# A change to a kernel

A Trainium2 kernel in Tile. Each change is traced through the code before it is run; then its result is given, and at the end why.

## The inputs

From the reference program:

~~~python
D_MODEL = 1024
BATCH = 1
SEQ = 128
DEPTH = 1
DEC_BATCH = 1
DEC_SEQ = 1024
PAST_LEN = 128
GRID_W = 64
GLA_HEADS = 4
GLA_DK = D_MODEL // 16
GLA_DV = D_MODEL // 8
GLA_LOWRANK = 16
GLA_GATE_NORM = 16.0
HGRN_HEADS = 4
HGRN_EXPAND = D_MODEL // 8
HGRN_DV = D_MODEL // 8
GLA_KW = GLA_HEADS * GLA_DK
GLA_VW = GLA_HEADS * GLA_DV
HGRN_KW = HGRN_HEADS * HGRN_EXPAND
HGRN_VW = HGRN_HEADS * HGRN_DV
IN_SIZES = (GLA_KW, GLA_KW, GLA_VW, GLA_VW, 2 * GLA_LOWRANK, HGRN_KW, 2 * HGRN_KW, HGRN_VW, HGRN_VW)
IN_WIDTH = GLA_KW * 2 + GLA_VW * 2 + 2 * GLA_LOWRANK + HGRN_KW * 3 + HGRN_VW * 2
FFN_HIDDEN = ((8 * D_MODEL // 3 + 127) // 128) * 128
CONV_W = 3
CHUNK = 16
EPS = 1e-6
kernel_name = 'hybrid_gla_hgrn2_diffusion_step'
_drawn_inputs = setup_inputs
def setup_inputs(seed: int = 0) -> dict:
    key = jax.random.key(seed)
    ks = jax.random.split(key, 24)
    n = lambda i, shape: jax.random.normal(ks[i], shape, jnp.float32)
    return {
        'x_prompt': n(0, (BATCH, SEQ, D_MODEL)),
        'x_sample': n(1, (DEC_BATCH, DEC_SEQ, D_MODEL)),
        'state_gla': 0.5 * n(2, (DEC_BATCH, DEPTH, 2, GLA_HEADS, GLA_DK, GLA_DV)),
        'state_hgrn': 0.5 * n(3, (DEC_BATCH, DEPTH, 2, HGRN_HEADS, HGRN_EXPAND, HGRN_DV)),
        'c': n(4, (DEC_BATCH, D_MODEL)),
        'c_ctx': n(5, (D_MODEL,)),
        'w_ada': 0.5 * D_MODEL ** -0.5 * n(6, (DEPTH, D_MODEL, 6 * D_MODEL)),
        'b_ada': 0.02 * n(7, (DEPTH, 6 * D_MODEL)),
        'norm1': 1.0 + 0.02 * n(8, (DEPTH, D_MODEL)),
        'norm2': 1.0 + 0.02 * n(9, (DEPTH, D_MODEL)),
        'w_in': D_MODEL ** -0.5 * n(10, (DEPTH, D_MODEL, IN_WIDTH)),
        'w_gla_up': GLA_LOWRANK ** -0.5 * n(11, (DEPTH, 2, GLA_LOWRANK, GLA_KW)),
        'b_gla': 0.1 * n(12, (DEPTH, 2, GLA_KW)),
        'hgrn_lb': 0.5 * n(13, (DEPTH + 1, 2, HGRN_KW)),
        'gla_norm': 1.0 + 0.02 * n(14, (DEPTH, GLA_DV)),
        'hgrn_norm': 1.0 + 0.02 * n(15, (DEPTH, HGRN_DV)),
        'w_out': D_MODEL ** -0.5 * n(16, (DEPTH, D_MODEL, D_MODEL)),
        'w_ffn_up': D_MODEL ** -0.5 * n(17, (DEPTH, D_MODEL, 2 * FFN_HIDDEN)),
        'ffn_conv': (CONV_W * CONV_W) ** -0.5 * n(18, (DEPTH, CONV_W, CONV_W, 2 * FFN_HIDDEN)),
        'b_ffn_conv': 0.02 * n(19, (DEPTH, 2 * FFN_HIDDEN)),
        'w_ffn_down': FFN_HIDDEN ** -0.5 * n(20, (DEPTH, FFN_HIDDEN, D_MODEL)),
        'final_norm': 1.0 + 0.02 * n(21, (D_MODEL,)),
    }
def setup_inputs(seed=0):
    import zlib
    import numpy as np
    out = dict(_drawn_inputs(seed))
    spreads = {}
    factors = {'state_gla': 8.0,
     'state_hgrn': 7.513,
     'norm2': 8.0,
     'gla_norm': 8.0,
     'hgrn_norm': 8.0,
     'b_ffn_conv': 8.0,
     'final_norm': 2.749}
    for name, (base, spread) in spreads.items():
        noise = np.random.default_rng([zlib.crc32(name.encode()), seed]).standard_normal(out[name].shape)
        drawn = base * np.exp(spread * noise) if base else spread * noise
        out[name] = __import__('jax').numpy.asarray(drawn.astype(out[name].dtype))
    for name, factor in factors.items():
        out[name] = (out[name] * factor).astype(out[name].dtype)
    return out
~~~

## The kernel

This version passes the check below. Parts that the changes do not touch are left out, as marked.

~~~python
from contextlib import ExitStack, nullcontext
from itertools import chain
import concourse.bass as bass
import concourse.tile as tile
from concourse import mybir
from concourse._compat import with_exitstack
F32 = mybir.dt.float32
F32R = mybir.dt.float32r
BF16 = mybir.dt.bfloat16
U8 = mybir.dt.uint8
AF = mybir.ActivationFunctionType
ALU = mybir.AluOpType
PSUM = bass.MemoryType.PSUM
DRAM = bass.MemoryType.DRAM
P = 128
D = 1024
NS = 1024
NT = 1152
NTILE = 9
KT = 8
BL = 384
# ... lines 22 to 40 left out
def kernel_body(ctx: ExitStack, tc: tile.TileContext, ins, outs, stop=None):
    nc = tc.nc
    y_prompt, y_sample, new_gla, new_hgrn = outs
    def pool(stack, name, bufs, space=None, side=None):
        kw = {} if space is None else {"space": space}
        if side is not None:
            kw["side"] = side
        return stack.enter_context(tc.tile_pool(name=name, bufs=bufs, reuse_waits="tile", **kw))
    mm = nc.tensor.matmul
# ... lines 50 to 52 left out
    def split_lo(eng, out, full, hi):
        return eng.tensor_tensor(out, full, hi.bitcast(F32), op=ALU.subtract)
# ... lines 55 to 67 left out
    scr_merged = [[dram.tile([P, 2, 2, BL], F32, name=f"scr_m{p}_{b}") for b in range(3)] for p in range(4)]
# ... lines 69 to 79 left out
    slots = {"w": [wpa], "raw": [rawp], "n": 0, "fixed": None, "raws": [], "hold": False, "held": []}
# ... lines 81 to 83 left out
    def next_raw():
        slots["raws"].append(slots["raws"].pop(0))
        return slots["raws"][-1]
    def load_w(srcs, shape, eng):
        if slots["fixed"]:
            raw = next_raw()
            hi, lo = slots["fixed"].pop(0)
            slots["fixed"].append((hi, lo))
        else:
            wp = turn("w")
            raw = turn("raw").tile([P] + shape, F32, name="raw", tag="raw")
            hi = wp["h"].tile([P] + shape, F32R, name="wh", tag="wh")
            lo = wp["l"].tile([P] + shape, F32R, name="wl", tag="wl")
        if isinstance(srcs, (list, tuple)):
            n = shape[-1] // len(srcs)
            for i, src in enumerate(srcs):
# ... lines 100 to 102 left out
        def split():
            nc.scalar.activation(hi, raw, AF.Copy)
            split_lo(eng, lo, raw, hi)
        if slots["hold"]:
            slots["held"].append(split)
        else:
            split()
        return hi, lo
    def split_w_out(f):
        for i, t in enumerate(load_w(w_out[f * P : (f + 1) * P, :], [D], nc.gpsimd)):
            nc.gpsimd.dma_start(scr_wo[f][:, i, :], t.bitcast(F32))
    def reload_w_out(f):
        slots["n"] += 1
        wp = turn("w")
        hi = wp["h"].tile([P, D], F32R, name="wh", tag="wh")
        lo = wp["l"].tile([P, D], F32R, name="wl", tag="wl")
        for i, t in enumerate((hi, lo)):
            nc.sync.dma_start(t.bitcast(F32), scr_wo[f][:, i, :])
        return hi, lo
    def w_cols(wap, c, eng):
        return load_w(wap[:, c : c + P].rearrange("(k p) c -> p k c", p=P), [KT, P], eng)
    def w_rows(wap, r, eng):
        return load_w(wap[r * P : (r + 1) * P, :], [D], eng)
    def w_wide(wap, cs, eng):
        n = 2 * P // len(cs)
        return [
            load_w(
                [wap[i * 512 : (i + 1) * 512, c : c + n].rearrange("(k p) c -> p k c", p=P) for c in cs],
                [4, 2 * P],
                eng,
            )
            for i in range(2)
        ]
    w_in = ins["w_in"][0]
    w_out = ins["w_out"][0]
    w_up = ins["w_ffn_up"][0]
# ... lines 139 to 146 stand in the diff
    def seq_w_out(*fs):
        for f in fs:
            stored.add(len(seq))
# ... lines 150 to 156 stand in the diff
            seq_cols(1024 + (2 * tau + i) * P)
        for c in (2080, 2592, 1568):
            seq_cols(c + tau * P)
        if tau == 0:
            seq_wide(3104)
        seq_w_out(2 * tau, 2 * tau + 1)
    seq_cols(3616)
    for c in (2080, 2592, 1568):
        seq_cols(c + 2 * P)
    seq_wide(3104 + 2 * P)
    seq_w_out(4, 5)
    seq_cols(3616 + P)
    for c in (2080, 2592, 1568):
        seq_cols(c + 3 * P)
    seq_w_out(6, 7)
    seq_cols(3616 + 2 * P)
    def held_cols():
        slots["hold"] = True
        w = w_cols(w_in, 3616 + 3 * P, nc.gpsimd)
        slots["hold"] = False
        return w
    seq.append((1, held_cols))
    n_in = len(seq)
    for f in (0, 1, 2, 7):
        seq.append((1, lambda f=f: reload_w_out(f)))
    seq.append((1, lambda: reload_w_out(0)))
    n_out = len(seq)
    lo_t, hi_t, lo_f, hi_f = slice(0, 512), slice(512, NS), slice(0, 512), slice(512, D)
    def row(c, fs):
        return w_down[c * P : (c + 1) * P, fs]
    PRODUCTS = {
        1: lambda j: (scr_g[2 * j][:, lo_t], row(2 * j, lo_f)),
        2: lambda j: (scr_g[2 * j + 1][:, lo_t], row(2 * j + 1, lo_f)),
# ... lines 190 to 198 left out
    def seq_product(p):
        for j in range(NPAIR):
            seq.append((1, lambda j=j: load_pair(p, j)))
    for p in (1, 2, 6):
        seq_product(p)
    seq.append((0, lambda: split_prompt()))
    for f in range(NHID):
        seq.append((1, lambda f=f: w_rows(w_down, f, nc.vector)))
    for p in (7, 5, 4, 3):
        seq_product(p)
    pos = {"used": 0, "issued": 0, "got": [], "end": n_in + 3, "slots": 3}
    def prefetch_w(limit=99):
        slots = 0
        k = pos["used"]
        while k < pos["end"] and slots + seq[k][0] <= min(limit, pos["slots"]):
            slots += seq[k][0]
            if k >= pos["issued"]:
                pos["got"].append(seq[k][1]())
                pos["issued"] = k + 1
            k += 1
    def next_w():
        prefetch_w()
        while pos["used"] in stored:
            pos["used"] += 1
            prefetch_w()
        pos["used"] += 1
        return pos["got"][pos["used"] - 1]
    def next_ws(n):
        prefetch_w()
        pos["used"] += n
        return pos["got"][pos["used"] - n : pos["used"]]
    es_ps1 = ExitStack()
    ps_mm = pool(es_ps1, "ps_mm", 2, PSUM)
    ps_lv = pool(es_ps1, "ps_lv", 2, PSUM)
    ps_x = pool(es_ps1, "ps_x", 1, PSUM)
    ps_o = pool(es_ps1, "ps_o", 2, PSUM)
    ps_a = pool(es_ps1, "ps_a", 1, PSUM)
    es_h = ExitStack()
    hp = pool(es_h, "h1", 48, side="right")
    es1 = ExitStack()
    pjp = pool(es1, "pj", 13)
    es0 = ExitStack()
# ... lines 241 to 247 stand in the diff
    nc.sync.dma_start(ident, ins["ident"])
    modr = {}
    def load_bias(gi, g):
        nc.vector.memset(modr[g], 0.0)
        t = modr[g][:, :]
        pitch = list(t.ap[0])[0]
        for v in range(2):
            dst = bass.AP(t.tensor, t.offset + v * pitch, [[32 * pitch, 4], [1, 512]])
            nc.scalar.dma_start(dst, ins["b_ada"][0, gi * 2048 : (gi + 1) * 2048].rearrange("(j n) -> j n", j=4))
    csil = rowp.tile([16, P], F32, name="csil")
    nc.scalar.activation(csil, crow, AF.Sigmoid)
    nc.vector.tensor_tensor(csil, csil, crow, op=ALU.mult)
    cT = mixc.tile([P, KT, 32], F32, name="cT")
    nc.vector.memset(cT, 0.0)
    pt = ps_x.tile([P, 512], F32, name="x", tag="x")
    nc.tensor.transpose(pt[:, 0:16], csil, ident[0:16, 0:16])
    nc.vector.tensor_copy(cT[:, :, 0:2], pt[:, 0:16].rearrange("p (v k) -> p k v", v=2))
    def ada_cols(g, js, dst):
        pt = ps_x.tile([P, 4, P], F32, name="x", tag="x")
        for q in range(4):
            nc.tensor.transpose(pt[:, q, :], modr[g][:, q * P : (q + 1) * P], ident)
        for jj, j in enumerate(js):
            nc.vector.tensor_copy(dst[:, 4 * jj : 4 * jj + 4, :], pt[:, :, 32 * j : 32 * j + 2])
    vrow = rowp.tile([P, P], F32, name="vrow")
    nc.vector.memset(vrow, 0.0)
    r = 0
    col = {}
    for nm, ap, n in (
        ("norm1", ins["norm1"].rearrange("o (k p) -> (o k) p", p=P), 8),
        ("norm2", ins["norm2"].rearrange("o (k p) -> (o k) p", p=P), 8),
        ("b_gla", ins["b_gla"].rearrange("o d (k p) -> (o d k) p", p=P), 4),
        ("lb", ins["hgrn_lb"].rearrange("l d (k p) -> (l d k) p", p=P), 16),
        ("gla_norm", ins["gla_norm"], 1),
        ("hgrn_norm", ins["hgrn_norm"], 1),
        ("conv_b", ins["b_ffn_conv"].rearrange("o (k p) -> (o k) p", p=P), 44),
    ):
        nc.scalar.dma_start(vrow[r : r + n, :], ap)
        col[nm] = r
        r += n
    vcol = const.tile([P, P], F32, name="vcol")
    x_in = {}
    begun = {}
    def chain_on(key, fn):
        with tc.issue_after(begun[key].ins) if key in begun else nullcontext():
            begun[key] = fn()
        return begun[key]
    def load_x(t):
        x_in[t] = (xp if t > 5 else wap_).tile([P, D], F32, name="xt", tag="xt" if t > 5 else "wa")
        chain_on("sp", lambda: nc.sync.dma_start(x_in[t], x_src(t)))
    def load_weight(n):
        def fn():
            prefetch_w(n)
            return anchor["load"]
        chain_on("sp", fn)
    def pmm(*args, **kw):
        return chain_on("pe", lambda: mm(*args, skip_group_check=True, **kw))
    def pturn(out, in_, by):
        return chain_on("pe", lambda: nc.tensor.transpose(out, in_, by))
    def rstd_of(sq_pool, x, tag, junk=None):
        if junk is None:
            junk = sq_pool.tile([P, D], BF16, name="junk", tag="junk" + tag, bufs=1)
        st = sq_pool.tile([P, 2], F32, name="st", tag="st" + tag, bufs=4)
        nc.scalar.activation(junk, x, AF.Square, accum_out=st[:, 0:1])
        nc.vector.tensor_scalar(st[:, 0:1], st[:, 0:1], 1.0 / D, EPS, op0=ALU.mult, op1=ALU.add)
        anchor["pow"] = nc.gpsimd.tensor_tensor(st[:, 1:2], st[:, 0:1], mhalf[:, 0:1], op=ALU.pow)
        return st
# ... lines 314 to 321 stand in the diff
        t = modA[i][:, :]
# ... lines 323 to 329 stand in the diff
    for j in range(2):
        nc.vector.tensor_tensor(
            sel[:, 2 * j : 2 * j + 2], ident[:, 32 * j : 32 * j + 2], ident[:, 64 + 32 * j : 66 + 32 * j], op=ALU.add
        )
    pt = ps_x.tile([P, 512], F32, name="x", tag="x")
    pturn(pt[:, 0:P], vrow, ident)
    nc.vector.tensor_copy(vcol, pt[:, 0:P])
    pieces_of = {}
    def load_piece(i, kt):
        wa = pieces_of[i, kt] = wap_.tile([P, 2, 512], F32, name="wa", tag="wa")
# ... lines 340 to 357 stand in the diff
        nc.vector.tensor_copy(b1[i], pt[:, :, 0:2])
        for v in range(2):
            nc.vector.scalar_tensor_tensor(
                s1[i][:, :, v],
                pt[:, :, 2 + v],
                one_c[:, 0:1],
                vcol[:, col["norm1"] + 4 * i : col["norm1"] + 4 * i + 4],
                op0=ALU.add,
                op1=ALU.mult,
            )
    lbt = mixc.tile([P, 4, 8], F32, name="lbt")
    l0 = vcol[:, col["lb"] : col["lb"] + 8]
    l1 = vcol[:, col["lb"] + 8 : col["lb"] + 16]
    nc.vector.tensor_tensor(lbt[:, 0, :], l0, l1, op=ALU.max)
    nc.vector.tensor_tensor(lbt[:, 1, :], l0, lbt[:, 0, :], op=ALU.subtract)
    nc.vector.tensor_tensor(lbt[:, 2, :], l1, lbt[:, 0, :], op=ALU.subtract)
    nc.scalar.activation(lbt[:, 1:3, :], lbt[:, 1:3, :], AF.Exp)
    nc.vector.tensor_tensor(lbt[:, 3, :], lbt[:, 1, :], lbt[:, 2, :], op=ALU.add)
    nc.vector.reciprocal(lbt[:, 3, :], lbt[:, 3, :])
    lb_c = mixc.tile([P, 8], F32, name="lb_c")
    om_c = mixc.tile([P, 8], F32, name="om_c")
    nc.vector.tensor_tensor(lb_c, lbt[:, 1, :], lbt[:, 3, :], op=ALU.mult)
    nc.vector.tensor_tensor(om_c, lbt[:, 2, :], lbt[:, 3, :], op=ALU.mult)
    h1h = [[hp.tile([P, BL], F32R, name=f"h1h{k}", tag="h") for _ in range(3)] for k in range(KT)]
    h1l = [[hp.tile([P, BL], F32R, name=f"h1l{k}", tag="h") for _ in range(3)] for k in range(KT)]
    def new_pj(nm):
        return pjp.tile([P, BL], F32, name=nm, tag="pj")
    def evac(ps, nm, scale=1.0):
        t = new_pj(nm)
        nc.scalar.activation(t, ps, AF.Copy, scale=scale)
        return t
    first_q, first_k = {}, {}
    wlr = rowp.tile([P, KT, 32], F32, name="wlr")
    turned_x, kept_t, lr_sum = {}, {}, {}
    def turn_x(g, kt):
        pool_, tag = ((ps_o, "o"), (ps_lv, "lv"))[kt % 2]
        pt = turned_x[g, kt] = pool_.tile([P, BL], F32, name="x", tag=tag)
        for i in range(3):
            pturn(pt[:, i * P : (i + 1) * P], x_in[3 * g + i][:, kt * P : (kt + 1) * P], ident)
    kept_x = {}
    def keep_x(g, kt, act=False):
# ... lines 399 to 406 stand in the diff
        if act:
            nc.scalar.activation(dst, turned_x[g, kt], AF.Copy)
        else:
            nc.vector.tensor_copy(dst, turned_x[g, kt])
        turned_x[g, kt] = dst
    def modulate(g, kt, act, lo_eng):
        src = turned_x[g, kt]
        t = kept_t[g, kt] = tp.tile([P, BL], F32, name="tt", tag="tt")
        for c0, c1, v in [(0, BL, 1)] if g < 2 else [(0, 2 * P, 1), (2 * P, BL, 0)]:
            s_, b_ = s1[kt // 4][:, kt % 4, v : v + 1], b1[kt // 4][:, kt % 4, v : v + 1]
            if act:
                nc.scalar.activation(t[:, c0:c1], src[:, c0:c1], AF.Identity, scale=s_, bias=b_)
            else:
                nc.vector.tensor_scalar(t[:, c0:c1], src[:, c0:c1], s_, b_, op0=ALU.mult, op1=ALU.add)
# ... lines 421 to 538 stand in the diff
    mraw = wap_.tile([P, 7, P], F32, name="mraw", tag="wa")
    chain_on("sp", lambda: nc.sync.dma_start(mraw, ins["masks"]))
    with tc.issue_after(begun["lo"].ins):
        nc.vector.tensor_copy(masks, mraw)
        for j in range(0, P, LB):
            nc.vector.tensor_copy(low_masks[j : j + LB], mraw[j : j + LB, 0:NLOW, j : j + LB])
    es0.close()
    s2 = const.tile([P, KT, 2], F32, name="s2")
    b2 = const.tile([P, KT, 2], F32, name="b2")
    gate1, conv_c, last_head, w_late, again = {}, [], [], {}, {}
    vp = pool(es1, "v", 4)
    fbp = pool(es1, "fb", 2)
    kp = pool(es1, "k", 2)
    ktp = pool(es1, "kt", 2)
    mp = pool(es1, "m15", 3)
    stp = pool(es1, "stt", 23)
    qp = pool(es1, "q", 5)
    sp = pool(es1, "s", 8)
    op_ = pool(es1, "on", 3)
    sm = pool(es1, "small", 4)
    BN = [slice(b * BL, (b + 1) * BL) for b in range(3)]
    ORDER = (2, 1, 0)
    T_ORDER = (6, 7, 8, 3, 4, 5, 0, 1, 2)
    def proj_d_steps(w, b, done):
        hi, lo = w
        ps = ps_mm.tile([P, BL], F32, name="mm", tag="mm")
        n = 0
        for kt in range(KT):
            for a, h in ((hi, h1h), (hi, h1l), (lo, h1h)):
                anchor["fill"] = mm(ps, a[:, kt, :], h[kt][b], start=(n == 0), stop=(n == 23))
                n += 1
            if kt == KT - 1:
                done(ps)
            yield 3 * BL
    def proj_t_steps(w, t, done):
        ps = ps_mm.tile([P, 2 * P], F32, name="mm", tag="mm")
        ts_ = slice(t % 3 * P, (t % 3 + 1) * P)
        n = 0
        for kt in range(KT):
            hi, lo = w[kt // 4]
            for h, a in ((h1h, hi), (h1h, lo), (h1l, hi)):
                anchor["fill"] = mm(
# ... lines 581 to 583 left out
            if kt == KT - 1:
                done(ps)
            yield 3 * 2 * P
    def cols_steps(into, nm, scale=1.0):
        w = next_w()
        for b in ORDER:
            def done(ps, b=b):
                into[b] = evac(ps, nm, scale)
            yield from proj_d_steps(w, b, done)
    def v_steps(into):
        w = next_w()
        vs = [vp.tile([P, NTILE, P], F32, name="v", tag="v") for _ in range(2)]
        into.extend(vs)
# ... lines 597 to 601 left out
    def g_steps(into, norm_col):
        w = next_w()
        for b in range(3):
            def done(ps, b=b):
# ... lines 606 to 611 left out
                into[b] = g
            yield from proj_d_steps(w, b, done)
    D_COLS, V_COLS = 9 * KT * BL, 3 * NTILE * KT * 2 * P
# ... lines 615 to 617 left out
    for n in range(6):
# ... lines 619 to 621 left out
        u.tau = n
        u.heads = [(0, 64), (64, P)] if u.gla else [(0, P)]
        u.q, u.k, u.f, u.bb = {}, {}, {}, {}
        u.v, u.g = [], [{} for _ in u.heads]
        u.tot, u.res, u.stf, u.stb = {}, {}, {}, {}
        groups.append(u)
# ... lines 628 to 631 left out
    def fill_steps():
        early = []
        for f in range(2):
            early.append(qp.tile([P, 2, BL], F32R, name="me", tag="Q"))
# ... lines 636 to 639 left out
        conv_c.append(late.tile([P, 396], F32, name="convc"))
# ... lines 641 to 660 left out
        ws = dict(enumerate(pos["got"][pos["used"] : pos["used"] + 2]))
# ... lines 662 to 669 left out
        ms.append(load_merged(0, 3))
# ... lines 671 to 681 left out
        for b in range(2):
            if b == 1:
                ms = [load_merged(b, p) for p in range(4)]
            for i in range(3):
# ... lines 686 to 688 left out
                ts_ = slice(i * P, (i + 1) * P)
                pss = {}
                for half, f in FIRST if t == 0 else [(half, f) for half in range(2) for f in range(7)]:
                    cs = slice(half * 512, (half + 1) * 512)
                    if f == 0:
                        pss[half] = ps_mm.tile([P, 512], F32, name="mm", tag="mm")
                    ps = pss[half]
                    for n, (a, wi) in enumerate(((0, 0), (0, 1), (1, 0))):
                        lhs = early[f][:, a, ts_] if b == 0 and f < 2 else ms[f // 2][:, f % 2, a, ts_]
                        anchor["fill"] = mm(ps, lhs, ws[f][wi][:, cs], start=(f + n == 0), stop=(f == 6 and n == 2))
# ... lines 699 to 723 left out
    def part_cols(into, nm, scale=1.0):
        parts.append((cols_steps, (into, nm, scale), D_COLS))
    def part_v(into):
        parts.append((v_steps, (into,), V_COLS))
    def part_g(n):
        u = groups[n]
        for i in range(len(u.heads)):
            parts.append((g_steps, (u.g[i], col["gla_norm" if u.gla else "hgrn_norm"]), D_COLS))
# ... lines 732 to 734 left out
    for n in range(2, 6):
        part_g(n - 2)
        m = groups[n]
        for into, nm in ((m.f, "fj"), (m.bb, "bj"), (m.q, "qj")):
            part_cols(into, nm)
# ... lines 740 to 744 left out
    parts.append((fill_steps, (), FILL_COLS))
    def all_steps():
        for fn, args, _ in parts:
# ... lines 748 to 750 left out
    def start_group(u):
        if u.gla:
            u.wup = wupp.tile([P, 2, P], F32, name="wup4", tag="wup")
            nc.sync.dma_start(u.wup, ins["w_gla_up_pad"][u.tau])
            src = [
                ins["state_gla"][0, 0, d, 2 * u.tau : 2 * u.tau + 2].rearrange("h k v -> (h k) v") for d in range(2)
            ]
            u.new = lambda d: new_gla[0, 0, d, 2 * u.tau : 2 * u.tau + 2].rearrange("h k v -> (h k) v")
# ... lines 759 to 764 left out
    def gates(u, b):
        fb = fbp.tile([P, 2, BL], F32, name="fb", tag="fb")
        k = kp.tile([P, 2, BL], F32, name="k", tag="k")
        if u.gla:
# ... lines 769 to 771 left out
            for d in range(2):
                ps = ps_o.tile([P, BL], F32, name="o", tag="o")
                mm(ps, u.wup[:, d, :], lrs, start=True, stop=True)
                bc = vcol[:, col["b_gla"] + 2 * d + u.tau : col["b_gla"] + 2 * d + u.tau + 1]
                first = nc.scalar.activation(k[:, d, :], ps, AF.Abs, bias=bc)
                pss.append(ps)
                bcs.append(bc)
            with tc.issue_after(first.ins), after("sigmoid"):
# ... lines 780 to 804 left out
    def levels(u, b, fb, k, k0):
        q = u.q[b]
        Q = qp.tile([P, 2, BL], F32, name="Q", tag="Q")
        Qf_, kf_, ff_ = flat(Q), flat(k), flat(fb)
        nc.vector.tensor_tensor(Q, fb, q.unsqueeze(1).to_broadcast([P, 2, BL]), op=ALU.mult)
        S = [sp.tile([P, 3, P], F32, name="S", tag="S") for _ in u.heads]
# ... lines 811 to 843 left out
        def burst(*parts):
            widths = [LB << max(lev - NLOW, 0) for lev, _, _ in parts]
            pss = [ps_lv.tile([P, 3 * sum(widths)], F32, name="lv", tag="lv") for _ in u.heads]
            strips, at = [], 0
            for w in widths:
                strips.append([ps[:, at : at + 3 * w].rearrange("p (i n) -> p i n", i=3) for ps in pss])
                at += 3 * w
            last = anchor.get("paced")
            with tc.high_priority(offset=BURST_AHEAD):
                for (lev, keys, src), got in zip(parts[::-1], strips[::-1]):
                    for i in range(3):
                        for j in range(P // LB):
                            js = slice(j * LB, (j + 1) * LB)
                            for ps, (r0, r1) in zip(got, u.heads):
                                with tc.issue_after(last.ins) if last is not None else nullcontext():
                                    last = mm(
# ... lines 860 to 867 left out
        def keep(lev, strip):
            for S_, SL_, ps in zip(S, SL, strip):
# ... lines 870 to 880 left out
        (diag, s0), last = burst((-1, k0, q), (0, k_0, Q))
        for SL_, ps in zip(SL, diag):
# ... lines 883 to 886 left out
        for lev in (1, 3, 5):
# ... lines 888 to 895 left out
            if lev == 3:
                for S_, SL_ in zip(S, SL):
# ... lines 898 to 905 left out
    def state_steps(u, b, k):
        tl = u.tot[b]
        for i in (2, 1, 0):
# ... lines 909 to 915 left out
            kts = ktp.tile([P, 2, P], F32, name="kt", tag="kt")
            d0, d1 = need[0], need[-1] + 1
            nc.scalar.activation(kts[:, d0:d1, :], pk[:, d0:d1, :], AF.Copy)
            yield "product", 0
            for d in need:
                for v, (r0, r1) in zip(u.v, u.heads):
                    anchor["mm"] = mm(pu[r0:r1, d, :], kts[:, d, r0:r1], v[:, c, :], start=True, stop=True, skip_group_check=True)
# ... lines 923 to 946 left out
    def out_first(u, i, b):
        r0, r1 = u.heads[i]
        S, Q = u.res[b][0][i], u.res[b][1]
        po = ps_o.tile([P, 3, P], F32, name="o", tag="o")
        for j in range(3):
            c = 3 * b + j
            o = po[:, j, :]
            cs = slice(j * P, (j + 1) * P)
            anchor["mm"] = mm(o, S[:, j, :], u.v[i][:, c, :], start=True, stop=(c == 8))
            if c < 8:
                mm(o, Q[r0:r1, 1, cs], u.stf[c][r0:r1, :], start=False, stop=False)
                anchor["mm"] = mm(o, Q[r0:r1, 0, cs], u.stb[c][r0:r1, :], start=False, stop=True)
        return out_norm(u, po)
    def out_norm(u, po):
        on = (pjp if u is groups[5] else op_).tile([P, 3, P], F32, name="on", tag="pj" if u is groups[5] else "on")
# ... lines 962 to 969 left out
    def out_inter(u, b):
        Q = u.res[b][1]
        pos_ = [ps_o.tile([P, 3, P], F32, name="o", tag="o") for _ in u.heads]
        for j in range(2 if b == 2 else 3):
            c = 3 * b + j
            for d, st in ((1, u.stf[c]), (0, u.stb[c])):
                for po, (r0, r1) in zip(pos_, u.heads):
                    anchor["mm"] = mm(
# ... lines 978 to 985 left out
    def out_scores(u, b, pos_):
        for S_, v, po in zip(u.res[b][0], u.v, pos_):
            for j in range(3):
                anchor["mm"] = mm(
# ... lines 990 to 993 left out
    def out_second(u, i, b, on):
# ... lines 995 to 1010 left out
        f = 2 * u.tau + i if u.gla else 4 + u.hd
        for j, part in enumerate((hi, lo)):
            nc.gpsimd.dma_start(scr_merged[f // 2][b][:, f % 2, j, :], part.bitcast(F32))
        merged_done.add((f, b))
    def out_steps(u):
        if u.gla:
            for b, (first, second) in enumerate(((7, 9), (10, 12), (15, 17)) if u.tau == 0 else ((9, 11), (12, 14), (15, 17))):
                yield "half", first
                pos_ = out_inter(u, b)
                yield "full", first
                ons = out_scores(u, b, pos_)
                for i, on in enumerate(ons):
# ... lines 1023 to 1025 left out
        before = None
# ... lines 1027 to 1039 left out
        def step(self, kind, slot=99):
# ... lines 1041 to 1047 left out
    ada_todo = [(g, kt, half) for g in "BC" for kt in range(KT) for half in range(2)]
    ada_ps = {}
    ada_open = []
    def ada_load(spare=False):
        if ada_todo:
            g, kt, half = ada_todo.pop(0)
# ... lines 1054 to 1057 left out
                piece = rawp.tile([P, 4, 256], F32, name="raw", tag="raw")
# ... lines 1059 to 1061 left out
            ada_open.append((g, kt, half, piece))
    def ada_product():
        if not ada_open:
            return
        g, kt, half, piece = ada_open.pop(0)
        if kt == 0 and half == 0:
            ada_ps[g] = ps_a.tile([P, 512], F32, name="ada", tag="ada")
        for j in range(4):
            mm(
                ada_ps[g][32 * j : 32 * j + 32, half * 256 : (half + 1) * 256],
                cT[:, kt, :],
                piece[:, j, :],
                start=(kt == 0 and half == 0),
                stop=(kt == KT - 1 and half == 1),
                skip_group_check=True,
            )
        if kt == KT - 1 and half == 1:
# ... lines 1079 to 1082 left out
    def drain(it):
        for _ in it:
# ... lines 1085 to 1096 left out
    for n, u in enumerate(groups):
# ... lines 1098 to 1102 left out
        if n == 5:
            anchor.pop("paced")
        for bi, b in enumerate(ORDER):
            fb, k, k0 = ready
            lv = levels(u, b, fb, k, k0)
            for slot in range(8):
                at = 8 * bi + slot
                last = anchor["mm"] = next(lv)
# ... lines 1111 to 1124 left out
                for part in range(2):
                    with tc.issue_after(last.ins):
                        if part == 0:
                            states.step("keys")
                            if n == 5:
                                while slots["held"]:
                                    slots["held"].pop(0)()
# ... lines 1132 to 1135 left out
                    stream(goal, None if n == bi == 0 else anchor["mm"] if n == 5 else last)
                    if n < 5 and slot % 2 == 0 and part == 1:
                        anchor["paced"] = anchor["fill"]
            drain(lv)
# ... lines 1140 to 1144 left out
    for it in (states, outs_):
        while it.next is not None:
            it.step(it.next[0])
            tail += 1
            stream(GOALS[6] + REST_COLS * tail / 13, anchor["mm"])
# ... lines 1150 to 1154 left out
    def run(eng, fn):
        if ran.get("free"):
            return fn()
        with tc.issue_after(ran[eng].ins) if eng in ran else nullcontext():
            ran[eng] = fn()
    UP0 = ("11", "12", "21", "22", "s1", "s2", "s4", "s3")
    def prepare_up():
# ... lines 1162 to 1172 left out
        def split(nm, place, keep):
# ... lines 1174 to 1177 left out
            for i, t in enumerate((hi, lo)):
# ... lines 1179 to 1228 left out
    def gate_bc(t, js, v):
        for half, j in enumerate(js):
            pt = ps_p.tile([P, 512], F32, name="x", tag="x")
            rr = 32 * j + v
            run("pe", lambda: mm(pt, ident[:, rr : rr + 1].to_broadcast([P, P]), modr["B"], start=True, stop=True))
# ... lines 1234 to 1243 left out
    pieces = (slice(0, 256), slice(256, 512))
    tmp = {i: accs[i][:, 0:1024].rearrange("p (k n) -> p k n", k=4) for i in accs}
    tt = nc.vector.tensor_tensor
# ... lines 1247 to 1265 left out
    def load_mh(t):
        mh = mhs_[t] = mhq.tile([P, 7, 2, P], F32R, name="mh", tag=f"mh{t % 2}")
        cs = slice((t - 6) * P, (t - 5) * P)
# ... lines 1269 to 1306 left out
    def turn2(k2):
        pt = turned[2, k2] = ps_p.tile([P, 2, 256], F32, name="x", tag="x")
        def fn():
            for h in range(2):
                kt = 2 * k2 + h
# ... lines 1312 to 1330 left out
    def head7(t):
        us[t] = ps_u.tile([P, D], F32, name="u", tag="u")
        ts_ = slice(t % 3 * P, (t % 3 + 1) * P)
        def fn():
            for n, (a, wi) in enumerate(((0, 0), (0, 1), (1, 0))):
                for cs in (slice(0, 512), slice(512, D)):
                    last = mm(
# ... lines 1338 to 1342 left out
    def heads(t, n0, n1):
        if n0 == 0:
            us[t] = ps_u.tile([P, D], F32, name="u", tag="u")
        def product(at):
            f = HEADS[t][at]
            for n, (a, wi) in enumerate(((0, 0), (0, 1), (1, 0))):
                lhs = last_head[2][:, a, (t - 6) * P : (t - 5) * P] if f == 7 else mhs_[t][:, f, a, :]
                for cs in (slice(0, 512), slice(512, D)):
                    last = mm(
# ... lines 1352 to 1354 left out
        for at in range(n0, n1):
# ... lines 1356 to 1389 left out
    for kt in range(0, KT, 2):
# ... lines 1391 to 1413 left out
    for kt in range(0, KT, 2):
# ... lines 1415 to 1443 left out
    for nm, fs in (("b22", (3, 4)), ("t2", (5, 6))):
        for x, f in zip("hl", fs):
# ... lines 1446 to 1488 left out
    wup = pool(ctx, "wup", 1)
# ... lines 1490 to 1499 left out
    HB["l"]["p"] = h2t.tile([P, KT, P], F32R, name="pl")
    gs = {}
    def next_slots(now, before22):
        for x in range(4):
            r2, r1 = [now["s1"], before22], [now["s4"], now["21"]]
            new = dict(zip(("21", "22"), r2 if x % 2 == 0 else r2[::-1]))
            new.update(zip(("11", "12"), r1 if x < 2 else r1[::-1]))
# ... lines 1507 to 1511 left out
    def last_pairs(plan):
        u = plan[-1]
        free = (set(range(9)) - set(u.values())).pop()
# ... lines 1515 to 1522 left out
    SLOT = plan_slots([dict(zip(("21", "22", "11", "12", "s1", "s4", "s2", "s3"), (6, 7, 4, 0, 3, 8, 2, 5)))])
# ... lines 1524 to 1537 left out
    def split_parts(c, names):
# ... lines 1539 to 1541 left out
        first = {"11": 0, "12": 0, "21": 2, "22": 2, "s1": 0, "s4": 1, "s2": 1, "s3": 3}[names[0]]
        raw = flat(t[:, first : first + len(ss)])
# ... lines 1544 to 1547 left out
        return lambda: nc.scalar.activation(hi, raw, AF.Copy), lambda eng: split_lo(eng, lo, raw, hi)
    def split_slots(c, names, eng):
        hi, lo = split_parts(c, names)
        hi()
        return lo(eng)
    def weight_sums(c, eng):
        r = {nm: at(c, nm) for nm in SLOT[c]}
        eng.tensor_tensor(r["s1"], r["21"], r["22"], op=ALU.add)
        eng.tensor_tensor(r["s2"], r["s1"], r["11"], op=ALU.subtract)
        eng.tensor_tensor(r["s4"], r["12"], r["s2"], op=ALU.subtract)
        return eng.tensor_tensor(r["s3"], r["11"], r["21"], op=ALU.subtract)
    def up_product(dst, c, a, b, start, stop, kts=range(4)):
        n = 3 * kts[0]
        for kt in kts:
            for x, y in (("h", "h"), ("h", "l"), ("l", "h")):
                last = mm(
# ... lines 1564 to 1573 left out
    W0 = {x: W0[:, i] for i, x in enumerate("hl")}
# ... lines 1575 to 1578 left out
    def load_first(nm, dst=None):
        for i, x in enumerate("hl"):
# ... lines 1581 to 1600 left out
    def prompt_work():
        for kt in range(KT):
# ... lines 1603 to 1612 left out
    def second_sum(to, a, b, op, eng):
        return eng.tensor_tensor(at(1, to), at(1, a), at(1, b), op=op)
# ... lines 1615 to 1624 left out
    def second_lo(*names, eng="pool"):
        run(eng, lambda: second[names](nc.vector if eng == "dve" else nc.gpsimd))
    def first_sums():
# ... lines 1628 to 1638 left out
        second_lo("11", "12", eng="dve")
    token_work()
    HB["h"]["p"] = again["late"].tile([P, KT, P], F32R, name="ph", tag="gate")
    copies = {"u2": u2p5[:, 0], "p5": u2p5[:, 1], "p1": p1_t}
    def conv_tiles(c):
# ... lines 1644 to 1649 left out
        used.append(ab)
# ... lines 1651 to 1665 left out
    def sum_copy(i, src):
        sums_todo.append(lambda: nc.gpsimd.dma_start(sums[i], src))
    def sum_add(i, src):
        for q in range(0, P, 32):
            qs = slice(q, q + 32)
            sums_todo.append(lambda qs=qs: nc.gpsimd.dma_start(sums[i][qs], src[qs], accum_op=ALU.add))
# ... lines 1672 to 1679 left out
    def conv_rows(u, ch, acc, ra=0, rb=NROW):
        wc = lambda t: convc[:, t * 44 + ch : t * 44 + ch + 1]
        bc = vcol[:, col["conv_b"] + ch : col["conv_b"] + ch + 1]
        anchor["rows"] = nc.scalar.activation(
# ... lines 1684 to 1721 left out
    def up(c, p, kts=range(4)):
# ... lines 1723 to 1726 left out
        chained(
            {
                1: lambda: up_product(X, c, "11", "b11", True, False),
                2: lambda: up_product(Z, c, "12", "b21", True, True),
                3: lambda: up_product(Y, c, "s4", "b22", False, True, kts),
# ... lines 1732 to 1743 left out
    def up_prompt(c, half):
        pk = pks[c]
        a, b = sorted(SLOT[c][f"{row}{half + 1}"] for row in (1, 2))
        def products():
            for kt in range(4):
                for n, (h, x) in enumerate((("h", "h"), ("h", "l"), ("l", "h"))):
                    last = mm(
# ... lines 1751 to 1773 left out
    def second_gate(c):
# ... lines 1775 to 1778 left out
        last = nc.gpsimd.tensor_tensor(accg, accg, accu, op=ALU.mult)
        nc.gpsimd.dma_start(scr_g[c], accg)
        if sums_todo and c > 0:
            with tc.issue_after(last.ins):
                sums_todo.pop(0)()
# ... lines 1784 to 1790 left out
    for c in range(NHID + 1):
# ... lines 1792 to 1795 left out
        if c == 0:
            u[0].append(ps_u.tile([P, NS], F32, name="u", tag="u"))
# ... lines 1798 to 1831 left out
        if c > 0:
            if last_c:
                up(c, 3, range(2))
            u[c].append(ps_u.tile([P, NS], F32, name="u", tag="u"))
# ... lines 1836 to 1847 left out
        if c == 0:
# ... lines 1849 to 1851 left out
            second_lo("s1", eng="dve")
# ... lines 1853 to 1873 left out
        if c == 0:
# ... lines 1875 to 1877 left out
            ran["act"] = anchor["rows"]
# ... lines 1879 to 1906 left out
    slots["fixed"] = [tuple(flat(W[k][:, a : a + 2]) for k in "hl") for a, _ in last_pairs(SLOT)]
# ... lines 1908 to 1910 left out
    pos.update(end=len(seq), slots=6)
# ... lines 1912 to 1929 left out
    def split_prompt():
        for c0 in range(0, NHID, 8):
# ... lines 1932 to 1935 left out
            cs = slice(c0, c0 + n)
# ... lines 1937 to 1955 left out
    def finish_root(t, first, parts=None):
        q = sq[t]
        nc.vector.tensor_scalar(q[:, 2:3], q[:, first : first + 1], 1.0 / D, EPS, op0=ALU.mult, op1=ALU.add)
        for i in parts or (1 - first,):
            nc.vector.scalar_tensor_tensor(q[:, 2:3], q[:, i : i + 1], 1.0 / D, q[:, 2:3], op0=ALU.mult, op1=ALU.add)
        nc.gpsimd.tensor_tensor(q[:, 3:4], q[:, 2:3], mhalf[:, 0:1], op=ALU.pow)
        nc.scalar.activation(ys[t][:, HF[first]], ys[t][:, HF[first]], AF.Copy, scale=q[:, 3:4])
    def finish_rest(t, first):
        y, q, last = ys[t], sq[t], 1 - first
# ... lines 1965 to 1968 left out
    def finish(t, first):
        finish_root(t, first)
        finish_rest(t, first)
# ... lines 1972 to 1976 left out
    def product(banks, start, stop, done, tail=0, head=0, beside={}, last=None):
        for js in ([tuple(range(head))] if head else []) + [(j,) for j in range(head, NPAIR - tail)] + ([tuple(range(NPAIR - tail, NPAIR))] if tail else []):
            ws = [next_w() for _ in js] if len(js) == 1 else next_ws(len(js))
            if js[0] in beside:
                beside[js[0]]()
            for i in range(4):
                ts_ = slice(i * P, (i + 1) * P)
                cols = pieces if last and i == 3 and js[-1] == NPAIR - 1 else (slice(0, 512),)
                for cs in cols:
                    for j, w in zip(js, ws):
                        for n, (a, b) in enumerate(((0, 0), (0, 1), (1, 0))):
                            with tc.issue_after(anchor["down"].ins) if j < head else nullcontext():
                                anchor["down"] = mm(
                                    banks[i][:, cs],
# ... lines 1991 to 2000 left out
    def copy_bank(into, nm):
        def done(i):
            into[i] = cp.tile([P, 512], F32, name=nm, tag=nm)
            nc.scalar.activation(into[i], xb[i], AF.Copy)
        return done
    def bank(pool_, nm):
        return [p.tile([P, 512], F32, name=nm, tag=nm) for p in pool_ for _ in range(2)]
# ... lines 2008 to 2012 left out
    def with_copy(t, half, src, into, op):
        def done(i):
            e = ep.tile([P, 512], F32, name="e", tag="e")
            nc.vector.tensor_tensor(e, src[i], into[i], op=op)
# ... lines 2017 to 2022 left out
    product(yb, True, True, with_copy(0, 0, yb, p1, ALU.add), beside=beside)
# ... lines 2024 to 2026 left out
    for c in range(NHID):
# ... lines 2028 to 2030 left out
        for n, (a, w) in enumerate(((g_ph, hi), (g_ph, lo), (g_pl, hi))):
            for half in range(2):
                mm(yb[half], a[:, c, :], w[:, HF[half]], start=(c == 0 and n == 0), stop=(c == NHID - 1 and n == 2))
# ... lines 2034 to 2054 left out
    def last_piece(i, cs):
        fs = slice(512 + cs.start, 512 + cs.stop)
# ... lines 2057 to 2064 left out
_INS = [
    "x_prompt", "x_sample", "state_gla", "state_hgrn", "c", "c_ctx", "w_ada", "b_ada", "norm1", "norm2",
    "w_in", "w_gla_up", "b_gla", "hgrn_lb", "gla_norm", "hgrn_norm", "w_out", "w_ffn_up", "ffn_conv",
# ... lines 2068 to 2089 left out
def build(nc, shapes, outs_kind="ExternalOutput", stop=None):
# ... lines 2091 to 2093 left out
    outs = [
        nc.dram_tensor(f"out_{i}_dram", s, F32, kind="ExternalOutput").ap() for i, (s, _) in enumerate(_OUTS)
# ... lines 2096 to 2098 left out
def kernel(**inputs):
# ... lines 2100 to 2105 left out
    arrays["w_gla_up_pad"] = _laid_out(arrays.pop("w_gla_up"))
# ... lines 2107 to 2109 left out
~~~

## The check

Each version is built for the chip and then run in the instruction-level simulator with its race detector on. The run must end, and the outputs must be finite and agree with the reference within bounds. A version can fail by a data race, a semaphore race, a deadlock, NaN or inf, wrong values, a read of memory that it has not written, or a refusal by the build. The simulator fills memory that was never written with NaN and refuses most reads of bytes that still belong to an earlier tile. Tile gives a tile its slot at its first write; tiles of one tag take their slots in the order in which the code first writes them, while other ready work may be reordered; a deadlock over slots is found when the kernel is built.

## Change 1, to the kernel above

~~~diff
--- before.py
+++ after.py
@@ -139,8 +139,8 @@
     w_down = ins["w_ffn_down"][0]
     w_ada = ins["w_ada"][0]
     seq = []
-    def seq_cols(c):
-        seq.append((1, lambda: w_cols(w_in, c, nc.gpsimd)))
+    def seq_cols(c, eng=nc.gpsimd):
+        seq.append((1, lambda: w_cols(w_in, c, eng)))
     def seq_wide(c, eng=nc.gpsimd):
         seq.append((2, lambda: w_wide(w_in, [c], eng)))
     stored = set()
@@ -150,7 +150,7 @@
             seq.append((1, lambda f=f: split_w_out(f)))
     for tau in range(2):
         seq_cols(tau * P)
-        seq_cols(256 + tau * P)
+        seq_cols(256 + tau * P, nc.gpsimd if tau else nc.vector)
         seq_wide(512 + 256 * tau, nc.gpsimd if tau else nc.vector)
     for tau in range(2):
         for i in range(2):
@@ -241,7 +241,7 @@
     rowp = pool(es0, "rows", 1)
     wap_ = pool(es0, "wa", 12)
     xp = pool(es0, "x", 3)
-    tp = pool(es0, "t", 7)
+    tp = pool(es0, "t", 8)
     crow = rowp.tile([16, P], F32, name="crow")
     nc.sync.dma_start(crow[0:8, :], ins["c_ctx"].rearrange("(k p) -> k p", p=P))
     nc.sync.dma_start(crow[8:16, :], ins["c"].rearrange("o (k p) -> (o k) p", p=P))
@@ -314,8 +314,6 @@
     def norm_x(t):
         st = rstd_of(tp, x_in[t], "p")
         nc.vector.tensor_scalar(x_in[t], x_in[t], st[:, 1:2], None, op0=ALU.mult)
-    for t in (6, 7, 8):
-        load_x(t)
     modA = [rowp.tile([P, 512], F32, name=f"modA{i}") for i in range(2)]
     for i in range(2):
         nc.vector.memset(modA[i], 0.0)
@@ -323,7 +321,7 @@
         pitch = list(t.ap[0])[0]
         for v in range(2):
             dst = bass.AP(t.tensor, t.offset + v * pitch, [[32 * pitch, 2], [1, 512]])
-            nc.scalar.dma_start(
+            nc.gpsimd.dma_start(
                 dst, ins["b_ada"][0, 0:2048].rearrange("(j h n) -> h j n", j=2, h=2)[i]
             )
     sel = rowp.tile([P, 4], F32, name="sel")
@@ -340,18 +338,20 @@
         src = w_ada[kt * P : (kt + 1) * P, 0:2048].rearrange("p (j h n) -> p h j n", j=2, h=2)[:, i]
         chain_on("sp", lambda: nc.sync.dma_start(wa, src))
     psA = {}
+    def ada_piece(i, kt):
+        if kt == 0:
+            psA[i] = ps_a.tile([P, 512], F32, name="ada", tag="ada")
+        for j in range(2):
+            r = 32 * j + 64 * (kt % 2) * i
+            pmm(psA[i][r : r + 32, :], cT[:, kt, :], pieces_of[i, kt][:, j, :], start=(kt <= i), stop=(kt >= KT - 1 - i))
     def ada_pair(i, k2):
-        if k2 == 0:
-            psA[i] = ps_a.tile([P, 512], F32, name="ada", tag="ada")
-        for a in range(2):
-            kt = 2 * k2 + a
-            for j in range(2):
-                r = 32 * (2 * a + j)
-                pmm(psA[i][r : r + 32, :], cT[:, kt, :], pieces_of[i, kt][:, j, :], start=(k2 == 0), stop=(k2 == 3))
+        for kt in (2 * k2, 2 * k2 + 1):
+            ada_piece(i, kt)
     s1 = [mixc.tile([P, 4, 2], F32, name=f"s1_{i}") for i in range(2)]
     b1 = [mixc.tile([P, 4, 2], F32, name=f"b1_{i}") for i in range(2)]
     def ada_first(i):
-        nc.vector.tensor_tensor(modA[i], psA[i], modA[i], op=ALU.add)
+        rows = slice(0, 64 + 64 * i)
+        nc.vector.tensor_tensor(modA[i][rows], psA[i][rows], modA[i][rows], op=ALU.add)
         pt = ps_x.tile([P, 4, 4], F32, name="x", tag="x")
         for q in range(4):
             pmm(pt[:, q, :], modA[i][:, q * P : (q + 1) * P], sel, start=True, stop=True)
@@ -399,8 +399,7 @@
         if g == 2:
             dst = new_pj("kept")
         elif kt % 2 == 0:
-            pool_, tag = (wap_, "wa") if (g, kt) == (0, 6) else (xp, "xt")
-            kept_x[g] = pool_.tile([P, 2, BL], F32, name="kept", tag=tag)
+            kept_x[g] = xp.tile([P, 2, BL], F32, name="kept", tag="xt")
             dst = kept_x[g][:, 0]
         else:
             dst = kept_x[g][:, 1]
@@ -421,118 +420,130 @@
         hi = h1h[kt][g]
         nc.scalar.activation(hi, t, AF.Copy)
         begun["lo"] = split_lo(lo_eng, h1l[kt][g], t, hi)
-    def lr_products(g, i):
+    def lr_products(g, kts):
         ps = ps_x.tile([P, BL], F32, name="x", tag="x")
-        for j in range(4):
-            kt = 4 * i + j
-            pmm(ps[32 * j : 32 * j + 32, :], wlr[:, kt, :], kept_t.pop((g, kt)), start=True, stop=True)
-        if i == 0:
+        for kt in kts:
+            j = kt % 4
+            pmm(
+                ps[32 * j : 32 * j + 32, :],
+                wlr[:, kt, :],
+                kept_t.pop((g, kt)),
+                start=(kt - kts[0] < 4),
+                stop=(kts[-1] - kt < 4),
+            )
+        if g not in lr_sum:
             lr_sum[g] = new_pj("lr")
             nc.scalar.activation(lr_sum[g], ps, AF.Copy)
         else:
             nc.vector.tensor_tensor(lr_sum[g], ps, lr_sum[g], op=ALU.add)
+        if kts[-1] == KT - 1:
             nc.scalar.dma_start(scr_lr[g], lr_sum[g])
-    def half_product(ps, w, g, kt):
+    def product_kt(ps, w, g, kt, first, last):
         hi, lo = w
         for n, (a, h) in enumerate(((hi, h1h), (hi, h1l), (lo, h1h))):
-            pmm(ps, a[:, kt, :], h[kt][g], start=(kt % 4 + n == 0), stop=(kt % 4 == 3 and n == 2))
-    def half_banks(g, i):
-        pool_, tag = (ps_lv, "lv") if i == 1 and g == 1 else (ps_mm, "mm")
-        return [pool_.tile([P, BL], F32, name=tag, tag=tag) for _ in range(2)]
-    def half_done(g, i, n, ps):
+            pmm(ps, a[:, kt, :], h[kt][g], start=(kt == first and n == 0), stop=(kt == last and n == 2))
+    def new_banks():
+        return [ps_mm.tile([P, BL], F32, name="mm", tag="mm") for _ in range(2)]
+    def sum_done(g, n, ps):
         into, nm, scale = ((first_q, "qj", 0.125), (first_k, "kj", 1.0))[n]
-        if i == 0:
+        if g not in into:
             into[g] = evac(ps, nm, scale)
         else:
             nc.vector.scalar_tensor_tensor(into[g], ps, scale, into[g], op0=ALU.mult, op1=ALU.add)
     for kt in range(4):
         load_piece(0, kt)
+    for t in (6, 7, 8):
+        load_x(t)
     load_weight(1)
-    for kt in (4, 5):
+    for kt in range(4, KT):
         load_piece(0, kt)
     load_weight(2)
-    for kt in (6, 7):
-        load_piece(0, kt)
     chain_on("sp", lambda: nc.sync.dma_start(wlr, w_in[:, 1536:1568].rearrange("(k p) c -> p k c", p=P)))
-    for t in (3, 4, 5, 0, 1, 2):
+    for t in (3, 4, 5):
         load_x(t)
     for kt in range(KT):
         load_piece(1, kt)
+    for t in (0, 1, 2):
+        load_x(t)
     wq = next_w()
     wk = pos["got"][1]
     for t in (6, 7, 8):
         norm_x(t)
     ada_pair(0, 0)
-    for kt in range(4, 8):
+    ada_pair(0, 1)
+    for kt in range(4, KT):
         turn_x(2, kt)
         keep_x(2, kt)
-    ada_pair(0, 1)
+    ada_pair(0, 2)
     for kt in range(4):
         turn_x(2, kt)
-    ada_pair(0, 2)
     ada_pair(0, 3)
     ada_first(0)
-    banks = half_banks(2, 0)
+    banks = new_banks()
     for kt in range(4):
         modulate(2, kt, kt % 2 == 1, nc.vector)
-        for ps, w in zip(banks, (wq, wk)):
-            half_product(ps, w, 2, kt)
-    for n, ps in enumerate(banks):
-        half_done(2, 0, n, ps)
-    lr_products(2, 0)
+    for kt in range(4):
+        product_kt(banks[0], wq, 2, kt, 0, 3)
+    sum_done(2, 0, banks[0])
+    lr_products(2, range(4))
+    for kt in range(4):
+        product_kt(banks[1], wk, 2, kt, 0, 3)
+    sum_done(2, 1, banks[1])
     for t in (3, 4, 5):
         norm_x(t)
     for kt in range(4):
         turn_x(1, kt)
-    banks = half_banks(1, 0)
-    for kt in range(4):
-        modulate(1, kt, kt % 2 == 1, (nc.gpsimd, nc.vector)[kt % 2])
-        turn_x(1, 4 + kt)
-        keep_x(1, 4 + kt, kt % 2 == 1)
+        modulate(1, kt, kt % 2 == 1, nc.vector)
+    ada_pair(1, 0)
+    banks = new_banks()
+    def both(g, kt, first, last):
         for ps, w in zip(banks, (wq, wk)):
-            half_product(ps, w, 1, kt)
+            product_kt(ps, w, g, kt, first, last)
+    def turn_keep(kt):
+        turn_x(1, kt)
+        keep_x(1, kt, kt % 2 == 1)
+    turn_keep(4)
+    both(1, 0, 0, 3)
+    ada_pair(1, 1)
+    turn_keep(5)
+    both(1, 1, 0, 3)
+    turn_keep(6)
+    turn_keep(7)
+    ada_pair(1, 2)
+    both(1, 2, 0, 3)
+    ada_pair(1, 3)
+    both(1, 3, 0, 3)
     for n, ps in enumerate(banks):
-        half_done(1, 0, n, ps)
-    lr_products(1, 0)
-    for t in (0, 1, 2):
-        norm_x(t)
-    ada_pair(1, 0)
-    for kt in range(4):
+        sum_done(1, n, ps)
+    ada_first(1)
+    lr_products(1, range(4))
+    for g in (2, 1):
+        banks = new_banks()
+        for kt in range(4, KT):
+            modulate(g, kt, kt == 5 or (g == 2 and kt == 7), nc.vector)
+        for kt in range(4, KT):
+            both(g, kt, 4, KT - 1)
+        for n, ps in enumerate(banks):
+            sum_done(g, n, ps)
+        if g == 2:
+            for t in (0, 1, 2):
+                norm_x(t)
+            lr_products(2, range(4, KT))
+            for kt in range(4):
+                turn_x(0, kt)
+                modulate(0, kt, kt == 2, (nc.gpsimd, nc.vector)[kt % 2])
+    lr_products(1, range(4, KT))
+    lr_products(0, range(4))
+    for kt in range(4, KT):
         turn_x(0, kt)
-    ada_pair(1, 1)
-    for kt in range(4):
         modulate(0, kt, kt % 2 == 1, (nc.gpsimd, nc.vector)[kt % 2])
-        turn_x(0, 4 + kt)
-        keep_x(0, 4 + kt, kt % 2 == 1)
-    banks = half_banks(0, 0)
-    for kt in range(4):
-        if kt == 0:
-            ada_pair(1, 2)
-        if kt == 2:
-            ada_pair(1, 3)
-        if kt == 3:
-            ada_first(1)
-        for ps, w in zip(banks, (wq, wk)):
-            half_product(ps, w, 0, kt)
-    for n, ps in enumerate(banks):
-        half_done(0, 0, n, ps)
-    lr_products(0, 0)
-    for g in (2, 1, 0):
-        banks = half_banks(g, 1)
-        for kt in range(4, 8):
-            modulate(g, kt, kt % 2 == 1, nc.vector)
-        for n, ps in enumerate(banks):
-            if g == 0:
-                for kt in range(4, 8):
-                    half_product(ps, (wq, wk)[n], g, kt)
-                half_done(g, 1, n, ps)
-        if g > 0:
-            for kt in range(4, 8):
-                for ps, w in zip(banks, (wq, wk)):
-                    half_product(ps, w, g, kt)
-            for n, ps in enumerate(banks):
-                half_done(g, 1, n, ps)
-        lr_products(g, 1)
+    banks = new_banks()
+    for n, w in enumerate((wq, wk)):
+        for kt in range(KT):
+            product_kt(banks[n], w, 0, kt, 0, KT - 1)
+        sum_done(0, n, banks[n])
+        if n == 0:
+            lr_products(0, range(4, KT))
     with tc.issue_after(begun["sp"].ins):
         next_w()
     begun["sp"] = anchor["load"]
~~~

### Trace

1. Hunks in order:
- `seq_cols` gains `eng`. The second weight entry (`256 + tau * P`, tau 0) is split on `nc.vector`.
- `tp` goes from 7 to 8 slots.
- `load_x` of 6, 7, 8 moves later on the "sp" chain.
- The `modA` bias DMAs move from the scalar queue to gpsimd.
- `ada_piece` replaces the inner loop of `ada_pair`; half 0 uses PSUM rows 0-63 only, half 1 all four quadrants. `ada_first` reads `rows`.
- `keep_x` always uses `xp` for g other than 2.
- `lr_products`, `product_kt`, `new_banks` and `sum_done` replace the half versions, and the main order is rewritten. This touches tags "tt", "wa", "xt", "pj", "mm", "x", "o", "lv", "ada".

2. Engine argument. `seq_wide(512 + 256 * tau, nc.gpsimd if tau else nc.vector)` already hands `nc.vector` to `load_w`, whose printed use is `split_lo(eng, lo, raw, hi)`. The new subtract reads two SBUF tiles, both full 128 partitions, so they start in one quadrant. The default argument also binds per entry. Legal.

3. Do the ada groups accumulate correctly?
- For i=0, `r = 32 * j + 64 * (kt % 2) * i` gives 0 and 32 for every kt, with `start=(kt <= 0)` and `stop=(kt >= 7)`. That is one group of eight in each of quadrants 0 and 1.
- For i=1, kt=0 writes rows 0 and 32, kt=1 writes 64 and 96, both with start (`kt <= 1`). kt=2..5 accumulate; kt=6 and 7 stop.
- The zero region is bank × quadrant in the Trainium skill's PSUM page, so the j=1 start does not clear j=0's bits, although they share one bank.

4. Are unwritten PSUM rows read for i=0? `rows = slice(0, 64 + 64 * i)` gives 0:64 for i=0, exactly the written rows, and 0:128 for i=1. Rows 64-127 of `modA[0]` keep the memset's zero, since the bias goes to rows 0, 1, 32 and 33. The `sel` matmul over 128 rows then adds zero for the upper half. Finite and right. The one PSUM input and one SBUF input of the add both start at partition 0.

5. Bias DMAs on gpsimd: fp32 to fp32 from HBM into SBUF, legal on that queue. The memset precedes them and `ada_first` follows; these are tracked accesses to the same tiles, ordered by Tile whatever the queue.

6. "wa" slots, 12, in write order: pieces (0,0..7), x3, x4, x5, pieces (1,0..7), x0, x1, x2.
- (1,0) is the twelfth. (1,1)..(1,7) take seven slots released by `ada_pair(0, *)`, and x0 takes the eighth.
- x1 and x2 need two more. `ada_pair(1, 0)` frees (1,0) and (1,1), whose loads stand earlier on "sp".
- Could PE be stuck before that pair? Beside the half-0 ada work, before it stand `turn_x(2, *)`, the group-2 products of kt 0..3 and `turn_x(1, 0..3)`. These need x3..x8 and the two weights, all loaded earlier on "sp". `norm_x` of 0, 1, 2 comes later. No cycle.

7. "xt" slots, 3: x6, x7, x8, then two kept tiles of g=1 (kt 4/5 and kt 6/7). The kept tiles wait for the last reader of x6..x8, `turn_x(2, 3)`, which precedes `turn_keep(4)` on the PE chain. g=0 keeps nothing: its `turn_x(0, 4..7)` is modulated straight from PSUM. The removed branch for `(0, 6)` has no remaining caller. In each kept tile the even kt writes half 0 and the odd kt half 1 before `modulate(1, 4..7)` reads them.

8. "tt" slots, 8, by counting live tiles:
- modulate(2,0..3): 4, read by `lr_products(2, range(4))`.
- modulate(1,0..3): 4 more at most, freed by `lr_products(1, range(4))`.
- modulate(2,4..7): 4, freed by `lr_products(2, range(4, KT))`, which is traced before modulate(0,0..3).
- modulate(0,0..3), then modulate(1,4..7) with group 0's four still held, since `lr_products(0, range(4))` comes after the loop: 4 + 4 = 8. Seven slots would have stalled (1,7) for a release behind its own products; eight fit.
- modulate(0,4..7) follows `lr_products(1, range(4, KT))` and `lr_products(0, range(4))` in trace order. Released in time.

9. "pj": 4 kept + 3 qj + 3 kj + 3 lr = 13, the pool's 13 slots. No reuse is needed inside this phase.

10. PSUM slots.
- "mm" has 2. Each `new_banks()` pair is fully read by `sum_done` before the next pair is first written on PE.
- "o" and "lv" have 2 each; `turn_x(2, 0..3)` fills all four after the keeps of 4..7. modulate(2,0..3) empties them with `s1[0]` from `ada_first(0)`, whose PE work uses "ada" and "x" only. Later turns come with their own modulate or keep.
- "x" has 1: vrow, ada_first(0), lr(2), ada_first(1), lr(1) and so on, each read by ACT or DVE before the next write. Nothing holds it while waiting on later PE work.
- "ada" has 1: psA[1] starts after ada_first(0) reads psA[0].

11. Values.
- With four kts, `kt - kts[0] < 4` and `kts[-1] - kt < 4` are both true, so each quadrant gets one independent product. The first call for a g copies, the second adds; `kts[-1] == KT - 1` sends `scr_lr[g]` once, after the add.
- For g=2 and 1, q and k are evacuated for kt 0..3 and added for 4..7 with scale 0.125 or 1. For g=0 a single group runs kt 0..7, 24 matmuls, and is evacuated once with scale.
- `both` closes over `banks`, rebound before each use: g=1 first half, the g=2 and g=1 second halves. The last section uses `banks[n]` directly.
- Every (g, kt) is modulated once: (2,0-3), (1,0-3), (2,4-7), (1,4-7), (0,0-3), (0,4-7). Those with kt ≥ 4 follow `ada_first(1)`.

12. Weights: `next_w()` for wq has slots 1+1 and the wide entry would make 4 > 3, so nothing new loads and `pos["got"][1]` is wk, as required. The closing `next_w()` adds wide (1+2=3) after the last products. `begun["lo"]` ends at modulate(0,7), with engine index 1, `nc.vector`, so the mask copies' `issue_after` still names their engine.

13. Space: "tt" grows by 384 × 4 = 1,536 bytes per partition. Several pools' sizes (weights, raw, constants) are left out, so the total cannot be formed; printed pools alone are large (48 × 1,536 in `hp`, 12 × 4,096 in `wap_`). This remains an open risk of refusal.

14. Weighing: no race, cycle, missing writer or wrong group is found in the printed lines. The riskiest new access is the read of half-filled psA[0], closed by `rows = slice(0, 64 + 64 * i)`; next is the eighth live "tt" tile, closed by `tp = pool(es0, "t", 8)`. The unseen space total is the main doubt. The forecast is a pass.

Verdict before the run: it passes the check (chance of passing: 77 in 100).

### Result

The version passed the check.

## Why change 1 passed

A near version deadlocked:

~~~text
DeadlockException: Deadlock detected!
Tile wup4_2379 (needed by I-2380, InstDMACopy from kernel.py::764) is waiting for a slot of tag 'wup' of pool 'wup' (bufs=1); all of that tag's slots are held by wup4_942.
Tile wh_891 (needed by I-894, InstActivation from kernel.py::104) is waiting for a slot of tag 'wh' (without tag= or offset=, a tile's tag is its name) of pool 'wh' (bufs=3); all of that tag's slots are held by wh_306, wh_320, wh_885.
Tile raw_1582 (needed by I-1585, InstDMACopy from kernel.py::102) is waiting for a slot of tag 'raw' (without tag= or offset=, a tile's tag is its name) of pool 'raw' (bufs=2); all of that tag's slots are held by raw_1034, raw_890.
[cut]
~~~

From that version to this one:

~~~diff
--- before.py
+++ after.py
@@ -242,5 +242,5 @@
     wap_ = pool(es0, "wa", 12)
     xp = pool(es0, "x", 3)
-    tp = pool(es0, "t", 7)
+    tp = pool(es0, "t", 8)
     crow = rowp.tile([16, P], F32, name="crow")
     nc.sync.dma_start(crow[0:8, :], ins["c_ctx"].rearrange("(k p) -> k p", p=P))
@@ -533,8 +533,9 @@
                 turn_x(0, kt)
                 modulate(0, kt, kt == 2, (nc.gpsimd, nc.vector)[kt % 2])
+    lr_products(1, range(4, KT))
+    lr_products(0, range(4))
     for kt in range(4, KT):
         turn_x(0, kt)
         modulate(0, kt, kt % 2 == 1, (nc.gpsimd, nc.vector)[kt % 2])
-    lr_products(1, range(4, KT))
     banks = new_banks()
     for n, w in enumerate((wq, wk)):
@@ -543,5 +544,5 @@
         sum_done(0, n, banks[n])
         if n == 0:
-            lr_products(0, range(KT))
+            lr_products(0, range(4, KT))
     with tc.issue_after(begun["sp"].ins):
         next_w()
~~~

Tag "tt" is the place that could most easily have broken: a `modulate` tile keeps its slot until `lr_products` reads it. When group 1's second half is modulated, tiles (0,0..3) are still held, so (1,4..7) makes eight live. `tp = pool(es0, "t", 8)` covers exactly that. `lr_products(1, range(4, KT))` and `lr_products(0, range(4))` then release all eight before (0,4..7).

The near version had seven slots. Tile (1,7) had to wait for a release, but (0,0..3) had their last read in `lr_products(0, range(KT))`, and (1,4..6) theirs in `lr_products(1, range(4, KT))`, behind `both(1, 7, ...)`, which needs (1,7)'s split. The `chain_on("pe", ...)` edges fix that order, so nothing could be released. Further on, `lr_products(0, range(KT))` behind the whole wq product held eight group-0 tiles, again one too many for seven.

The printed message names only stalls downstream: `wh_891` waits while `wh_306`, `wh_320` and `wh_885` hold the three slots. The first two are likely wq and wk, whose products never end. The "tt" line is likely in the cut part. Eight slots with the old release order was not run; by the count it fits. The rule comes from the code's order and from slots being given at first write.

On a chip. No chip run of this version is shown, and a pass in the simulator leaves that open.

The trace in hindsight. The forecast was right. Step 8 decided it: it counted 4 + 4 = 8 live "tt" tiles and said that seven slots "would have stalled (1,7) for a release behind its own products", which is the near version's first cycle. Recounted: "pj" 4 + 3 + 3 + 3 = 13, "wa" 8 + 3 + 1 = 12 before the first reuse, 24 matmuls for group 0, and 1 + 1 + 2 = 4 against 3 weight slots. Step 13 rested on left-out pool sizes; the build settles that doubt, since the 1,536 added bytes fit. Step 2 relied on `eng` being used as in the printed `split_lo(eng, lo, raw, hi)`, with part of `load_w` left out.

To carry over. When products are reordered so that tiles of one tag wait longer for their last reader, count the live tiles at each first write, and check that the reader that frees a slot does not stand behind the waiting tile on a forced engine order.
